# A change to a kernel

A Trainium2 kernel in Tile. Each change is traced through the code before it is run; then its result is given, and at the end why.

## The inputs

From the reference program:

~~~python
D_MODEL = 1024
BATCH = 1
SEQ = 256
DEPTH = 2
CTX_LEN = 256
GRID_W = 64
GLA_HEADS = 4
GLA_KEY = D_MODEL // 2
GLA_VAL = D_MODEL
GLA_DK = GLA_KEY // GLA_HEADS
GLA_DV = GLA_VAL // GLA_HEADS
GLA_GATE_RANK = 16
GLA_TAU = 16.0
GLA_CHUNK = 64
MLA_HEADS = D_MODEL // 128
MLA_Q_RANK = 3 * D_MODEL // 8
MLA_KV_RANK = D_MODEL // 4
MLA_NOPE = 128
MLA_ROPE = 64
MLA_V = 128
MLA_SCALE = (MLA_NOPE + MLA_ROPE) ** -0.5
ROPE_F = MLA_ROPE // 4
ROPE_BASE = 10000.0
Q_BLOCK = 128
CONV_CH = D_MODEL
CONV_WIDTH = 31
D_FF = 128 * ((8 * D_MODEL // 3 + 127) // 128)
FFN_CONV_WIDTH = 3
DN_ALPHA = (2.0 * DEPTH) ** 0.25
DN_BETA = (8.0 * DEPTH) ** -0.25
NORM_EPS = 1e-6
IN_SPLITS = (GLA_KEY, GLA_KEY, GLA_VAL, GLA_VAL, GLA_GATE_RANK, GLA_GATE_RANK,
             MLA_Q_RANK, MLA_KV_RANK, MLA_ROPE, 2 * CONV_CH, 3 * D_MODEL)
N_IN = sum(IN_SPLITS)
N_MIXERS = 4
HEAD_DIM = 64
N_HEADS = D_MODEL // HEAD_DIM
ROT_DIM = HEAD_DIM // 4
ROPE_THETA = 500000.0
N_HEADS_DIL = 8
def setup_inputs(seed=0):
    out = dict(first_inputs(seed))
    for name, value in second_inputs(seed + 1).items():
        if name != "x":
            out[name + "_2"] = value
    return out
def setup_inputs(seed=0):
    import zlib
    import numpy as np
    out = dict(_drawn_inputs(seed))
    spreads = {}
    factors = {'ctx': 7.696,
     'c_ctx': 4.781,
     'b_ada': 5.178,
     'b_in': 8.0,
     'gla_wa_f': 8.0,
     'gla_ba_f': 8.0,
     'gla_wa_b': 8.0,
     'gla_ba_b': 8.0,
     'gla_norm_g': 8.0,
     'mla_q_norm': 8.0,
     'mla_kv_norm': 8.0,
     'mla_wuq': 8.0,
     'mla_wukv': 3.214,
     'mla_wo': 2.933,
     'conv_db': 8.0,
     'conv_ln_g': 8.0,
     'conv_ln_b': 8.0,
     'ffn_db': 8.0,
     'g_ple_2': 7.563}
    for name, (base, spread) in spreads.items():
        noise = np.random.default_rng([zlib.crc32(name.encode()), seed]).standard_normal(out[name].shape)
        drawn = base * np.exp(spread * noise) if base else spread * noise
        out[name] = __import__('jax').numpy.asarray(drawn.astype(out[name].dtype))
    for name, factor in factors.items():
        out[name] = (out[name] * factor).astype(out[name].dtype)
    return out
~~~

## The kernel

This version passes the check below. Parts that the changes do not touch are left out, as marked.

~~~python
from contextlib import ExitStack
from fractions import Fraction
import numpy as np
import concourse.bass as bass
from concourse import mybir
F32 = mybir.dt.float32
F32R = mybir.dt.float32r
BF16 = mybir.dt.bfloat16
I32 = mybir.dt.int32
U8 = mybir.dt.uint8
ALU = mybir.AluOpType
AF = mybir.ActivationFunctionType
AX = mybir.AxisListType
PSUM = bass.MemoryType.PSUM
P = 128
D = 1024
NK = 8
TX = 256
T2 = 512
ALPHA = 4.0 ** 0.25
EPS = 1e-6
MLA_SCALE = 192.0 ** -0.5
FFC = 22
NEG = -1.0e30
CQ, CK, CV, CR = 0, 512, 1024, 2048
CAF, CAB, CMQ, CMKV, CMKR, CCONV, CGATE = 3072, 3088, 3104, 3488, 3744, 3808, 5856
def _fm(v):
    return np.asarray(v).reshape(-1, P).T
def _ws(w, width):
    k, m = w.shape
    return w.reshape(k // P, P, m // width, width).transpose(2, 1, 0, 3).reshape(m // width, P, -1)
def _as(w, kper, width):
    k, n = w.shape
    a = w.reshape(k // (P * kper), kper, P, n // width, width)
    return a.transpose(3, 0, 2, 1, 4).reshape(-1, P, kper * width)
def _pairs(a, b):
    k = a.shape[0]
    return np.stack([a.reshape(k, -1, P), b.reshape(k, -1, P)], axis=2).reshape(k, -1)
# ... lines 39 to 70 left out
_SMALL = {"b_in": (8928,), "conv_dw": (31, 1024), "conv_db": (1024,), "conv_ln_g": (1024,), "conv_ln_b": (1024,),
          "gla_norm_g": (1024,), "mla_q_norm": (384,), "mla_kv_norm": (256,), "ln1_g": (1024,), "ln1_b": (1024,),
          "ln2_g": (1024,), "ln2_b": (1024,), "ffn_dw": (3, 5632), "ffn_db": (5632,)}
_, OFF = _small({k: np.zeros(v, np.float32) for k, v in _SMALL.items()})
G2 = ["g_mix_pre", "g_mix_post", "g_ffn_pre", "g_ffn_post", "g_ple"]
def _consts():
# ... lines 77 to 104 left out
    c["k_lmask"] = m.reshape(P, -1)
    c["k_tri"] = np.concatenate([np.where(j >= i, -1.0, 0.0), -np.ones((P, P))], axis=1).astype(np.float32)
    c["k_sbm"] = np.concatenate([np.eye(P), np.where(j < i, 0.0, NEG)], axis=1).astype(np.float32)
    dm = np.full((P, 2, 3, TX), NEG)
# ... lines 109 to 125 left out
    def put(name, arr):
        o[name] = f(arr)
# ... lines 128 to 165 left out
    put("dv", np.concatenate([_as(wd[:, g, 2], 2, 512) for g in range(3)]))
    put("dlo", _ws(a["w_out_dil_2"][0], 256))
    for i in range(2):
        put(f"ffi{i}", _ws(a["w_ff_in_2"][i], P))
        put(f"ffo{i}", _ws(a["w_ff_out_2"][i], P))
        put(f"plg{i}", _ws(a["w_ple_gate_2"][i], P))
        put(f"ple{i}", _ws(a["w_ple_2"][i], 512))
    put("pT", np.stack([a["p_2"][i, 0].T.reshape(2, P, TX).transpose(1, 0, 2).reshape(P, 512) for i in range(2)]))
    put("g2", np.concatenate([_fm(a[n + "_2"][i]) for i in range(2) for n in G2], axis=1))
    put("pos", a["positions_2"].astype(np.int32).reshape(2, P).T)
    for k, v in _consts().items():
        put(k, v)
    return o
class Builder:
    HP = 100000
    CAT = ((1, 2), (2, 6))
    AAT = (0, 2, 4, 6)
    AM = 1
    AF = (8, 0)
    FILL = (((2, 2, 2), (2, 2, 2)), ((0, 0, 0), (0, 0, 0)))
    W2 = (4, 4)
    LP = 400
    CPM = 5
    GRP = 3
    GRO = 2
    CONVS = ((0, 1, 1, 1), (1, 1, 1, 1))
    PLB = 3
    ATB = 3
    def __init__(self, tc, I, out, dump=None, upto=None):
        self.tc, self.nc, self.I, self.out = tc, tc.nc, I, out
        self.dumps = dump or {}
        self.upto = upto
        self.n = 0
    def t(self, pool, shape, dt=F32, tag=None, bufs=None):
        self.n += 1
        kw = {}
        if bufs is not None:
            kw["bufs"] = bufs
        return pool.tile(shape, dt, name=f"{tag}_{self.n}", tag=tag, **kw)
    def chunks(self, pool, n, dt, tag, k=NK, bufs=None):
        return [self.t(pool, [P, n], dt, tag, bufs or k) for _ in range(k)]
    marks = None
    def mark(self, name):
        if self.marks is not None:
            self.marks.append((int(self.nc.get_next_instruction_name()[2:]), name))
    def dump(self, name, aps):
        if name in self.dumps:
            for c, ap in enumerate(aps):
                self.nc.gpsimd.dma_start(out=self.dumps[name][:, c, :], in_=ap)
    def tmp(self, n=512, tag="tmp", bufs=2):
        return self.t(self.tp, [P, self.tw], F32, tag, bufs)[:, :n]
    def mmps(self):
        return self.t(self.pmm, [P, 512], F32, "mm")
    def atps(self):
        return self.t(self.pat, [P, 512], F32, "at") if self.pat else self.mmps()
    def bigps(self):
        return self.t(self.pbig, [P, 1024], F32, "big")
    def col(self, n=4):
        return self.t(self.tp, [P, 8], F32, "col", 8)[:, :n]
    def split(self, hi, lo, src):
        self.nc.scalar.copy(out=hi, in_=src)
        self.nc.vector.tensor_tensor(out=lo, in0=src, in1=hi.bitcast(F32), op=ALU.subtract)
    def load(self, ap, width):
        nc = self.nc
        with self.tc.high_priority(self.HP):
            wf = self.t(self.wp, [P, 1024], F32, "wf", self.wb[0])
            nc.sync.dma_start(out=wf[:, :width], in_=ap)
            wh = self.t(self.wp, [P, 1024], F32R, "wh", self.wb[1])
            wl = self.t(self.wp, [P, 1024], F32R, "wl", self.wb[1])
            nc.scalar.copy(out=wh[:, :width], in_=wf[:, :width])
            nc.vector.tensor_tensor(out=wl[:, :width], in0=wf[:, :width], in1=wh[:, :width].bitcast(F32), op=ALU.subtract)
        return wh, wl
    def mm3(self, ps, a, b, first, last):
        mm = self.nc.tensor.matmul
        mm(ps, a[0], b[0], start=first, stop=False)
        mm(ps, a[0], b[1], start=False, stop=False)
        mm(ps, a[1], b[0], start=False, stop=last)
    def ws(self, ap, k, x, c0, c1, width=P, ps=None, k0=0, first=True, last=True):
        w = self.load(ap, k * width)
        m = min(width, P)
        outs = []
        for i in range(max(1, width // P)):
            p = ps if ps is not None else self.mmps()
            for kk in range(k):
                o = kk * width + i * P
                self.mm3(p[:m, : c1 - c0], (w[0][:, o:o + m], w[1][:, o:o + m]),
                         (x[0][k0 + kk][:, c0:c1], x[1][k0 + kk][:, c0:c1]), first and kk == 0, last and kk == k - 1)
            outs.append(p)
        return outs
    def wsg(self, aps, x, c0, c1, k=NK):
        ws = [self.load(ap, k * P) for ap in aps]
        ps = [self.mmps() for _ in aps]
        for kk in range(k):
            for p, w in zip(ps, ws):
                self.mm3(p[:, : c1 - c0], (w[0][:, kk * P:kk * P + P], w[1][:, kk * P:kk * P + P]),
                         (x[0][kk][:, c0:c1], x[1][kk][:, c0:c1]), kk == 0, kk == k - 1)
        return ps
    def wsl(self, aps, x, c0, c1, group):
        group = min(group, self.GRP)
        if group:
            yield from self.wsg(aps[:group], x, c0, c1)
        for ap in aps[group:]:
            yield self.ws(ap, NK, x, c0, c1)[0]
    def as_(self, name, base, nb, x, toks, n=512, kper=2):
        pss = [self.mmps() for _ in toks]
        for b in range(nb):
            w = self.load(self.I[name][base + b], kper * n)
            for ps, tk in zip(pss, toks):
                for kk in range(kper):
                    k = b * kper + kk
                    sl = slice(tk * P, tk * P + P)
                    self.mm3(ps[:, :n], (x[0][k][:, sl], x[1][k][:, sl]),
                             (w[0][:, kk * n:kk * n + n], w[1][:, kk * n:kk * n + n]), k == 0, k == nb * kper - 1)
        return pss
    @staticmethod
    def sub(ap, off, dims):
        return bass.AP(tensor=ap.tensor, offset=ap.offset + off, ap=[ap.ap[0]] + [list(d) for d in dims])
    def pin(self):
        return self.tc.keep_in_program_order(self.nc.scalar.preload_act_table_set("natural_log_exp_and_others"))
    def tokens(self, S, n, ones, ps, o):
        for j in range(n // P):
            self.nc.tensor.matmul(ps[:, o + j:o + j + 1], S[:, j * P:(j + 1) * P], ones, start=True, stop=True)
    def spread(self, cols, n):
        ps = self.atps()
        for j in range(n // P):
            self.nc.tensor.matmul(ps[:, j * P:(j + 1) * P], self.sub(cols, j, [[0, P]]), self.ident, start=True, stop=True)
        return ps
    def rsq(self, v, m):
        r = self.col(m)
        self.nc.gpsimd.tensor_tensor(out=r, in0=v, in1=self.mhalf[:, :m], op=ALU.pow)
        return r
    def rms_cols(self, S, n, ones):
        m = n // P
        ps = self.atps()
        self.tokens(S, n, ones, ps, 0)
        v = self.col(m)
        self.nc.vector.tensor_scalar(out=v, in0=ps[:, :m], scalar1=EPS, scalar2=None, op0=ALU.add)
        return self.rsq(v, m)
    def rms_bc(self, S, n, ones):
        return self.spread(self.rms_cols(S, n, ones), n)
    def sumsq(self, S, c, src, n, sq=None):
        nc = self.nc
        if c == 0:
            nc.scalar.activation(out=S, in_=src, func=AF.Square)
        else:
            sq = self.tmp(n, "sq") if sq is None else sq
            nc.scalar.activation(out=sq, in_=src, func=AF.Square)
            nc.vector.tensor_tensor(out=S, in0=S, in1=sq, op=ALU.add)
    def ln_start(self, pool, n):
        return [self.t(pool, [P, 512], F32, x, 1)[:, :n] for x in ("lnK", "lnS", "lnQ")]
    def ln_chunk(self, st, z, c, n, prev, sq=None):
        nc = self.nc
        K, S, Q = st
        if c == 0:
            ps = self.atps()
            nc.tensor.matmul(ps[:, :n], self.ones128, z, start=True, stop=True)
            nc.scalar.copy(out=K, in_=ps[:, :n])
        nc.vector.tensor_tensor(out=z, in0=z, in1=K, op=ALU.subtract)
        if c == 1:
            nc.vector.tensor_tensor(out=S, in0=prev, in1=z, op=ALU.add)
        elif c > 1:
            nc.vector.tensor_tensor(out=S, in0=S, in1=z, op=ALU.add)
        self.sumsq(Q, c, z, n, sq)
    def fill(self, n):
        for _ in range(n):
            self.ada_next()
    def ln_end(self, st, n, fill=(0, 0, 0)):
        nc = self.nc
        _, S, Q = st
        m = n // P
        self.fill(fill[0])
        ps = self.atps()
        self.tokens(S, n, self.one_1024, ps, 0)
        self.tokens(Q, n, self.one_1024, ps, m)
        mean = self.atps()
        nc.tensor.matmul(mean[:, :n], self.ones1024, S, start=True, stop=True)
        a, b, v = self.col(m), self.col(m), self.col(m)
        nc.vector.tensor_copy(out=a, in_=ps[:, :m])
        nc.vector.scalar_tensor_tensor(out=b, in0=a, scalar=-1.0, in1=a, op0=ALU.mult, op1=ALU.mult)
        nc.vector.scalar_tensor_tensor(out=v, in0=ps[:, m:2 * m], scalar=EPS, in1=b, op0=ALU.add, op1=ALU.add)
        r = self.rsq(v, m)
        self.fill(fill[1])
        r = self.spread(r, n)
        self.fill(fill[2])
        return mean, r
    def ln_apply(self, z, mean, r, n):
        nc = self.nc
        nc.vector.tensor_tensor(out=z, in0=z, in1=mean[:, :n], op=ALU.subtract)
        nc.vector.tensor_tensor(out=z, in0=z, in1=r[:, :n], op=ALU.mult)
    def ada_next(self):
        next(self.adas, None)
    def ada_start(self, half, pool):
        ps = self.mmps()
        for k in range(NK):
            wa = self.t(pool, [P, 1024], F32, "wa", 16)
            with self.tc.high_priority(self.HP):
                self.nc.sync.dma_start(out=wa, in_=self.I["ada0"][half, k])
            self.ada_mm(ps[:, :256], k, [wa[:, j * 256:j * 256 + 256] for j in range(4)])
        self.ada_end(ps, 2, 0, 0, half * 4)
    def ada_steps(self, l, which):
        ps = self.mmps()
        for k in range(NK):
            w = []
            for v in range(2):
                with self.tc.high_priority(self.HP):
                    wf = self.t(self.wp, [P, 1024], F32, "wf", self.wb[0])
                    self.nc.sync.dma_start(out=wf, in_=self.I["ada"][l, which + v, k])
                w += [wf[:, 0:512], wf[:, 512:1024]]
            self.ada_mm(ps, k, w)
            if k < NK - 1:
                yield
        self.ada_end(ps, 4, l, which, 0)
        yield
    def ada_mm(self, ps, k, w):
        for j in range(4):
            self.nc.tensor.matmul(ps[j * 32:j * 32 + 32], self.cf[:, k, :], w[j], start=k == 0, stop=k == NK - 1, skip_group_check=True)
    def ada_end(self, ps, nm, l, which, c0):
        nc = self.nc
        ms = self.tmp(nm * P, "sq")
        nc.scalar.copy(out=ms, in_=ps[:, :nm * P])
        pt = self.atps()
        for m in range(nm):
            nc.tensor.matmul(self.sub(pt, 2 * m, [[2 * nm, 4], [1, 2]]), ms[:, m * P:(m + 1) * P], self.sel, start=True, stop=True)
        for v in range(2):
            dst = self.mod[l][:, which + v, c0:c0 + 2 * nm, :]
            src = pt[:, v * 4 * nm:(v + 1) * 4 * nm].rearrange("p (c s) -> p c s", s=2)
            bias = self.sub(self.bada, l * 48 + (which + v) * 8 + c0, [[1, 2 * nm], [0, 2]])
            nc.vector.scalar_tensor_tensor(out=dst, in0=src, scalar=1.0 if which + v in (1, 4) else 0.0, in1=bias, op0=ALU.add, op1=ALU.add)
    def modcol(self, l, which, c, s):
        return self.mod[l][:, which, c, s:s + 1]
    def sm(self, l, name, c=0):
        o = OFF[name] + c
        return self.small[l][:, o:o + 1]
    def fold(self, l, which, lg, g, b):
        nc = self.nc
        f = self.t(self.cp, [P, 2, NK, 2], F32, "fold", 2)
        sc, sh = self.mod[l][:, which + 1], self.mod[l][:, which]
        gg = self.sub(self.small[lg], OFF[g], [[1, NK], [0, 2]])
        bb = self.sub(self.small[lg], OFF[b], [[1, NK], [0, 2]])
        nc.vector.tensor_tensor(out=f[:, 0], in0=sc, in1=gg, op=ALU.mult)
        nc.vector.tensor_tensor(out=f[:, 1], in0=sc, in1=bb, op=ALU.mult)
        nc.vector.tensor_tensor(out=f[:, 1], in0=f[:, 1], in1=sh, op=ALU.add)
        return f
    def affine(self, hi, lo, src, scale, bias, streams):
        nc = self.nc
        n = TX * streams
        v = self.tmp(n)
        for s in range(streams):
            sl = slice(s * TX, s * TX + TX)
            nc.scalar.activation(out=v[:, sl], in_=src[:, sl], func=AF.Identity, scale=scale(s), bias=bias(s))
        self.split(hi[:, :n], lo[:, :n], v)
    def conv_proj(self, l, h, cv, st, c, streams):
        nc = self.nc
        n = TX * streams
        pa = self.ws(self.I[f"wconv{l}"][2 * c], NK, h, 0, n)[0]
        yield
        self.mark(f"conv{l}")
        pg = self.ws(self.I[f"wconv{l}"][2 * c + 1], NK, h, 0, n)[0]
        sg = self.tmp(n, "ffu", 3)
        nc.scalar.activation(out=sg, in_=pg[:, :n], func=AF.Sigmoid, bias=self.sm(l, "b_conv", 8 + c), scale=1.0)
        u = self.t(self.cvp, [P, 512], F32, "cvu", 1)[:, :n]
        nc.vector.scalar_tensor_tensor(out=u, in0=pa[:, :n], scalar=self.sm(l, "b_conv", c), in1=sg, op0=ALU.add, op1=ALU.mult)
        yield u
    def conv_taps(self, l, u, cv, st, c, streams):
        nc = self.nc
        n = TX * streams
        y = cv[c]
        nc.vector.tensor_scalar(out=y, in0=u, scalar1=self.sm(l, "dw", c * 31 + 15), scalar2=self.sm(l, "db", c), op0=ALU.mult, op1=ALU.add)
        y2 = y.rearrange("p (s t) -> p s t", t=TX)
        u2 = u.rearrange("p (s t) -> p s t", t=TX)
        for k in range(31):
            d = k - 15
            if d == 0:
                continue
            lo, hi = max(0, -d), TX - max(0, d)
            nc.vector.scalar_tensor_tensor(out=y2[:, :, lo:hi], in0=u2[:, :, lo + d:hi + d], scalar=self.sm(l, "dw", c * 31 + k),
                                           in1=y2[:, :, lo:hi], op0=ALU.mult, op1=ALU.add)
        self.ln_chunk(st, y, c, n, cv[0], u)
    def conv_post(self, l, cv, st, streams):
        nc = self.nc
        n = TX * streams
        mean, r = self.ln_end(st, n)
        for c in range(NK):
            self.ln_apply(cv[c], mean, r, n)
        for c in range(NK):
            nc.scalar.activation(out=cv[c], in_=cv[c], func=AF.Silu, scale=self.sm(l, "cg", c), bias=self.sm(l, "cb", c))
    def gla_v(self, l, h, hd):
        nc = self.nc
        bv = self.tmp(256, "ffu", 3)
        nc.sync.dma_start(out=bv, in_=self.I[f"bv{l}"][:, hd * 256:hd * 256 + 256])
        v = self.t(self.gp, [P, 4, 256], F32, "v", 2)
        pss = [self.mmps() for _ in range(2)]
        for b in range(2):
            w = self.load(self.I[f"wv{l}"][hd * 2 + b], 1024)
            for tk in range(4):
                ps = pss[tk // 2][:, tk % 2 * 256:tk % 2 * 256 + 256]
                for kk in range(4):
                    k = b * 4 + kk
                    sl = slice(tk * P, tk * P + P)
                    wk = slice(kk * 256, kk * 256 + 256)
                    terms = ((h[0], w[0]), (h[0], w[1]), (h[1], w[0]))
                    for i, (x, y) in enumerate(terms):
                        nc.tensor.matmul(ps, x[k][:, sl], y[:, wk], start=tk % 2 == 0 and k == 0 and i == 0, stop=k == 7 and i == 2, skip_group_check=True)
        for j in range(2):
            nc.vector.tensor_tensor(out=v[:, 2 * j:2 * j + 2, :], in0=pss[j].rearrange("p (a b) -> p a b", a=2), in1=self.sub(bv, 0, [[0, 2], [1, 256]]), op=ALU.add)
        return v
    def gla_r(self, l, h, r, c, n):
        ps = self.ws(self.I[f"wr{l}"][c], NK, h, 0, n)[0]
        self.nc.scalar.activation(out=r[c], in_=ps[:, :n], func=AF.Silu, bias=self.sm(l, "b_r", c), scale=1.0)
    def gla_af(self, l, h, zt):
        nc = self.nc
        ps = self.ws(self.I[f"waf{l}"][0], NK, h, 0, T2, width=32)[0]
        nc.gpsimd.memset(zt[32:33, :], 1.0)
        nc.scalar.activation(out=zt[0:32, :], in_=ps[:32, :], func=AF.Identity, bias=self.small[l][0:32, OFF["b_af"]:OFF["b_af"] + 1], scale=1.0)
    def gla_qk(self, l, hd, pq, pk, need_ctx):
        nc = self.nc
        qk = self.t(self.gp, [P, 2, T2], F32, "qk", 2)
        nq = T2 if need_ctx else TX
        nc.vector.tensor_scalar(out=qk[:, 0, :nq], in0=pq[:, :nq], scalar1=self.sm(l, "b_q", hd), scalar2=128.0 ** -0.5, op0=ALU.add, op1=ALU.mult)
        nc.scalar.activation(out=qk[:, 1, :], in_=pk, func=AF.Identity, bias=self.sm(l, "b_k", hd), scale=1.0)
        return qk
    def gla_unit(self, l, hd, s, qk, zt, wga, full, pin):
        nc = self.nc
        sl = slice(s * TX, s * TX + TX)
        tot = self.t(self.gp, [P, 3, TX], F32, "tota", 2)
        zp = self.atps()
        for d in range(2):
            nc.tensor.matmul(zp[:, d * TX:(d + 1) * TX], wga[:, d, :], zt[:, sl], start=True, stop=True)
        zc = self.tmp(512)
        nc.vector.tensor_scalar(out=zc, in0=zp, scalar1=-40.0, scalar2=None, op0=ALU.max)
        with self.tc.issue_after(pin.ins):
# ... lines 497 to 502 left out
        if full:
            q2 = self.sub(qk, s * TX, [[0, 2], [1, TX]])
            nc.vector.tensor_tensor(out=pl[:, 0:2, :], in0=q2, in1=tot[:, 0:2, :], op=ALU.mult)
        nc.scalar.copy(out=pl[:, 2:4, :], in_=self.sub(qk, T2 + s * TX, [[0, 2], [1, TX]]))
        att = None
        if full:
            att = self.t(self.gp, [P, 2, 2, P], F32, "att", self.ATB)
            dg = self.sub(att, 0, [[3 * P, 2], [1, P]])
            ps = self.atps()
            for jc in range(2):
                c = slice(s * TX + jc * P, s * TX + jc * P + P)
                nc.tensor.matmul(ps[:, jc * P:(jc + 1) * P], qk[:, 1, c], qk[:, 0, c], start=True, stop=True)
            nc.vector.tensor_tensor(out=dg, in0=ps[:, 0:TX].rearrange("p (c i) -> p c i", c=2), in1=self.sub(self.eye2, 0, [[0, 2], [1, P]]), op=ALU.mult)
        for lv in range(8):
# ... lines 517 to 520 left out
            if full:
                ps = self.atps()
                if lv < 7:
                    ki = self.t(self.gp, [P, TX], F32, "ki", 2)
                    nc.scalar.copy(out=self.sub(ki, 0, [[2 * w, nb], [w, 2], [1, w]]), in_=kv)
                for jc in range(2):
                    if lv < 7:
# ... lines 528 to 550 left out
    def gla_units(self, l, hd, qk, zt, need_ctx):
        wga = self.t(self.gp, [33, 2, P], F32, "wga", 2)
        self.nc.sync.dma_start(out=wga, in_=self.I[f"wga{l}"][hd])
        pin = self.pin()
        c = self.gla_unit(l, hd, 1, qk, zt, wga, need_ctx, pin)
        x = self.gla_unit(l, hd, 0, qk, zt, wga, True, pin)
        return c, x
    def gla_finish(self, l, hd, units, v, r, need_ctx):
# ... lines 559 to 566 left out
        nc.scalar.copy(out=kt, in_=tp.rearrange("p (a b) -> p a b", a=4))
# ... lines 568 to 571 left out
        st = self.t(self.gp, [P, 2, 256], F32, "st", 1)
        nc.scalar.copy(out=st, in_=sp.rearrange("p (d e) -> p d e", d=2))
        n = T2 if need_ctx else TX
        po = []
        S = self.tmp(n, "S", 1)
# ... lines 577 to 593 left out
    def rope(self, x, perm, cos, sin):
        nc = self.nc
        ps = self.atps()
        nc.tensor.matmul(ps[:, :TX], perm, x, start=True, stop=True)
        u = self.tmp(TX)
        nc.vector.tensor_tensor(out=u, in0=ps[:, :TX], in1=sin, op=ALU.mult)
        nc.vector.tensor_tensor(out=x, in0=x, in1=cos, op=ALU.mult)
        nc.vector.tensor_tensor(out=x, in0=x, in1=u, op=ALU.add)
    def mla_latents(self, l, h, lat, lo, hi, pool=None):
# ... lines 603 to 605 left out
        ones, g = (self.one_384, "mqg") if q else (self.one_256, "mkg")
        us = []
        S = self.t(pool, [P, n], F32, "lS") if pool else self.tmp(n, "S", 1)
# ... lines 609 to 619 left out
    def mla_kr(self, l, h, kr):
        ps = self.ws(self.I[f"wmla{l}"][5], NK, h, 0, T2)[0]
        self.nc.scalar.activation(out=kr, in_=ps, func=AF.Identity, bias=self.sm(l, "b_mla", 5), scale=1.0)
        self.rope(kr[:, 0:TX], self.perm, self.axial[:, 0:TX], self.axial[:, TX:T2])
# ... lines 624 to 649 left out
        ps = self.ws(self.I[f"wuqr{l}"][p], 3, ql, 0, nq)[0]
        nc.scalar.copy(out=qr[:, :nq], in_=ps[:, :nq])
# ... lines 652 to 659 left out
    def mla_probs(self, pr_, kr, u):
        nc = self.nc
        e, s, qc = u
        (qns, qr), (kns, _) = pr_
        es = slice(e * 64, e * 64 + 64)
        k0, nk = (0, T2) if s == 0 else (TX, TX)
        q = slice(s * TX + qc * P, s * TX + qc * P + P)
        sc = self.atps()[:, :nk]
        nc.tensor.matmul(sc, qns[e][:, q], kns[e][:, k0:k0 + nk], start=True, stop=False)
        nc.tensor.matmul(sc, qr[es, q], kr[es, k0:k0 + nk], start=False, stop=True)
        return self.softmax(sc, nk, MLA_SCALE)
    def mla_values(self, pr_, p, u, pr, st, y, nq):
# ... lines 672 to 675 left out
        kc = nk // P
        if s == 0 and qc == 0:
            st["o"] = self.mmps()
        if qc == 0:
            st["pt"] = self.t(self.ap, [P, 4, TX], F32, "pt", 2)
        o, pt = st["o"], st["pt"]
        tp = self.atps()
        for c in range(kc):
            nc.tensor.transpose(tp[:, c * P:(c + 1) * P], pr[:, c * P:(c + 1) * P], self.ident)
        nc.vector.tensor_copy(out=pt[:, :kc, qc * P:(qc + 1) * P], in_=tp[:, :nk].rearrange("p (c i) -> p c i", i=P))
        if qc == 1:
            for c in range(kc):
                nc.tensor.matmul(o[:, s * TX:(s + 1) * TX], v[:, k0 // P + c, e * P:(e + 1) * P], pt[:, c, :], start=c == 0, stop=c == kc - 1)
            if s == nq // TX - 1:
                nc.scalar.copy(out=y[2 * p + e], in_=o[:, :nq])
    def mla(self, l, lat, kr, y, conv):
        nq = T2 if l == 0 else TX
        units = [(e, s, qc) for e in range(2) for s in range(nq // TX) for qc in range(2)]
        wait, st = [], {}
        def flush(n):
            while len(wait) > n:
                self.mla_values(*wait.pop(0), st, y, nq)
        for p in range(4):
# ... lines 699 to 702 left out
            for i, u in enumerate(units):
                pr = self.mla_probs(pr_, kr, u)
                flush(1)
                wait.append((pr_, p, u, pr))
                if l == 0 and i in self.AAT:
                    self.ada_next()
                if i in self.CAT[len(units) // 8]:
                    conv(self.CONVS[1][p])
                    self.mark(f"mla{l}")
        self.mark(f"mla{l}")
        flush(0)
    def softmax(self, sc, n, scale):
        nc = self.nc
        st = self.col(4)
        nc.vector.tensor_reduce(out=st[:, 0:1], in_=sc, axis=AX.X, op=ALU.max)
        nc.vector.tensor_scalar(out=st[:, 1:2], in0=st[:, 0:1], scalar1=-scale, scalar2=None, op0=ALU.mult)
        pr = self.tmp(n, "ffu", 3)
        nc.scalar.activation(out=pr, in_=sc, func=AF.Exp, bias=st[:, 1:2], scale=scale, accum_out=st[:, 2:3])
        nc.vector.reciprocal(out=st[:, 3:4], in_=st[:, 2:3])
        nc.vector.tensor_scalar(out=pr, in0=pr, scalar1=st[:, 3:4], scalar2=None, op0=ALU.mult)
        return pr
    def merge(self, l, b, name, h, y, mg, n, first, hook):
        nc = self.nc
        for m in range(NK):
            pg = self.ws(self.I[f"wgate{l}"][b * 8 + m], NK, h, 0, n)[0]
            sg = self.tmp(n)
            nc.scalar.activation(out=sg, in_=pg[:, :n], func=AF.Sigmoid, bias=self.sm(l, "b_gate", b * 8 + m), scale=1.0)
            hook(m)
            if l == 0 and m < self.AM:
                self.ada_next()
            pw = self.ws(self.I[f"{name}{l}"][m], NK, y, 0, n)[0]
            if first:
                nc.vector.tensor_tensor(out=mg[m], in0=pw[:, :n], in1=sg, op=ALU.mult)
            else:
                nc.vector.tensor_tensor(out=sg, in0=pw[:, :n], in1=sg, op=ALU.mult)
                nc.vector.tensor_tensor(out=mg[m], in0=mg[m], in1=sg, op=ALU.add)
    def splitall(self, pool, src, n):
        hi = self.chunks(pool, n, F32R, "yh", bufs=11)
        lo = self.chunks(pool, n, F32R, "yl", bufs=11)
        for c in range(NK):
            self.split(hi[c], lo[c], src[c])
        return hi, lo
    def gated(self, l, ps, c, which, streams):
        u = self.tmp(TX * streams)
        for s in range(streams):
            sl = slice(s * TX, s * TX + TX)
            self.nc.scalar.activation(out=u[:, sl], in_=ps[:, sl], func=AF.Identity, scale=self.modcol(l, which, c, s))
        return u
    def layer(self, l, x_src, h):
        nc, tc = self.nc, self.tc
        ns = 2 if l == 0 else 1
        n = TX * ns
        ctx = l == 0
        lp = ExitStack()
        yp = lp.enter_context(tc.tile_pool(name=f"y{l}", bufs=1))
        sm = self.t(yp, [P, self.I["small"].shape[2]], F32, "small")
        nc.sync.dma_start(out=sm, in_=self.I["small"][l])
        self.small[l] = sm
        cv = self.chunks(yp, n, F32, "M")
        r = self.chunks(yp, n, F32, "R")
        cs = ExitStack()
        self.cvp = cs.enter_context(tc.tile_pool(name=f"cv{l}", bufs=1, side="right"))
        cst = self.ln_start(self.tp, n)
        left = list(range(NK))
        def conv_steps():
            for c in left:
                self.mark(f"conv{l}")
                for u in self.conv_proj(l, h, cv, cst, c, ns):
                    if u is None:
                        yield
                with tc.high_priority(-self.LP):
                    self.conv_taps(l, u, cv, cst, c, ns)
                yield
        steps = conv_steps()
        def conv(n=2):
            for _ in range(n):
                next(steps, None)
        lq = ExitStack()
        lk = ExitStack()
        kp = lk.enter_context(tc.tile_pool(name=f"kv{l}", bufs=1, side="right"))
        lat = [[None] * 3 + self.chunks(kp, T2, F32R, f"lat{x}", 2) for x in "hl"]
        kr = self.t(kp, [P, T2], F32, "kr")
        with tc.tile_pool(name=f"gla{l}", bufs=1) as self.gp:
# ... lines 786 to 789 left out
            def qk(hd):
                self.mark(f"glap{l}")
                pq = self.ws(self.I[f"wqk{l}"][2 * hd], NK, h, 0, nq)[0]
                pk = self.ws(self.I[f"wqk{l}"][2 * hd + 1], NK, h, 0, T2)[0]
                return self.gla_qk(l, hd, pq, pk, ctx)
            def units(hd, q):
                self.mark(f"gla{l}")
                return self.gla_units(l, hd, q, zt, ctx)
            def vv(hd):
                self.mark(f"glap{l}")
                return self.gla_v(l, h, hd)
            def fin(hd, u, v):
                self.mark(f"glaf{l}")
                self.gla_finish(l, hd, u, v, r, ctx)
            def rr(*cs_):
                self.mark(f"glap{l}")
                for c in cs_:
                    self.gla_r(l, h, r, c, n)
# ... lines 808 to 823 left out
        ys = lq.enter_context(tc.tile_pool(name=f"ym{l}", bufs=1))
        ym = self.chunks(ys, n, F32, "ym")
        with tc.tile_pool(name=f"lat{l}", bufs=1) as ap:
# ... lines 827 to 830 left out
            with tc.tile_pool(name=f"ls{l}", bufs=1) as sp:
                self.mla_latents(l, h, lat, 0, 3, sp)
            with tc.tile_pool(name=f"mla{l}", bufs=1) as self.ap:
# ... lines 834 to 836 left out
        ysp = lq.enter_context(tc.tile_pool(name=f"ys{l}", bufs=1))
# ... lines 838 to 841 left out
        def convs(m):
            if m % 3 == 1:
                conv()
                self.mark(f"mergeg{l}")
        def post(m):
            if m == self.CPM:
                self.mark(f"convpost{l}")
                self.conv_post(l, cv, cst, ns)
                self.mark(f"mergem{l}")
        self.merge(l, 0, "wo_gla", h, y, mg, n, True, convs)
        self.mark(f"splitm{l}")
        y = self.splitall(ysp, ym, n)
        self.mark(f"mergem{l}")
        self.merge(l, 1, "wo_mla", h, y, mg, n, False, post)
        self.dump(f"yconv{l}", cv)
        cs.close()
        self.mark(f"splitc{l}")
        y = self.splitall(ysp, cv, n)
        self.mark(f"mergec{l}")
        self.merge(l, 2, "wo_conv", h, y, mg, n, False, lambda m: None)
        self.mark(f"wout{l}")
        y = self.splitall(ysp, mg, n)
        z = self.chunks(yp, n, F32, "R")
        st = self.ln_start(self.tp, n)
        for c, ps in enumerate(self.wsl([self.I[f"wout{l}"][c] for c in range(NK)], y, 0, n, 4)):
            u = self.gated(l, ps, c, 2, ns)
            nc.vector.scalar_tensor_tensor(out=z[c], in0=x_src(c), scalar=ALPHA, in1=u, op0=ALU.mult, op1=ALU.add)
            self.ln_chunk(st, z[c], c, n, z[0])
        lq.close()
        if l == 1:
            self.xs.close()
        self.mark(f"ln1_{l}")
        mean, rs = self.ln_end(st, n, self.FILL[l][0])
        f = self.fold(l, 3, l, "l1g", "l1b")
        h2 = self.new_h()
        for c in range(NK):
            self.ln_apply(z[c], mean, rs, n)
            self.affine(h2[0][c], h2[1][c], z[c], lambda s: f[:, 0, c, s:s + 1], lambda s: f[:, 1, c, s:s + 1], ns)
        for c in range(NK):
            nc.scalar.activation(out=z[c], in_=z[c], func=AF.Identity, scale=self.sm(l, "l1g", c), bias=self.sm(l, "l1b", c))
        self.dump(f"x1_{l}", z)
        zz = self.chunks(yp, n, F32, "M")
        st = self.ln_start(self.tp, n)
        step = 8 if l == 0 else 11
        with tc.tile_pool(name=f"ff{l}", bufs=1) as fp:
            parts = [(a, min(a + step, FFC)) for a in range(0, FFC, step)]
            hid = {}
            def up(i):
                a, b = parts[i]
                k = b - a
                hd = (self.chunks(fp, n, F32R, "fh", k, 2 * step), self.chunks(fp, n, F32R, "fl", k, 2 * step))
                hid[i] = hd
                gen = self.wsl([self.I[f"wup{l}"][j] for j in range(2 * a, 2 * b)], h2, 0, n, 4 if i == 0 else 0)
                for j in range(a, b):
                    uv = []
                    for q in range(2):
                        ps = next(gen)
                        if l == 0 and j % 8 < self.AF[0] and q:
                            self.ada_next()
                        c = q * 22 + j
                        u = self.tmp(n, "ffu", 3)
                        nc.scalar.activation(out=u, in_=ps[:, :n], func=AF.Identity, scale=self.sm(l, "fdw", c * 3 + 1), bias=self.sm(l, "fdb", c))
                        u2 = u.rearrange("p (s t) -> p s t", t=TX)
                        p2 = ps[:, :n].rearrange("p (s t) -> p s t", t=TX)
                        for k, o, i0 in ((0, slice(1, TX), slice(0, TX - 1)), (2, slice(0, TX - 1), slice(1, TX))):
                            nc.vector.scalar_tensor_tensor(out=u2[:, :, o], in0=p2[:, :, i0], scalar=self.sm(l, "fdw", c * 3 + k),
                                                           in1=u2[:, :, o], op0=ALU.mult, op1=ALU.add)
                        uv.append(u)
                    nc.scalar.activation(out=uv[0], in_=uv[0], func=AF.Silu)
                    nc.vector.tensor_tensor(out=uv[1], in0=uv[0], in1=uv[1], op=ALU.mult)
                    self.split(hd[0][j - a], hd[1][j - a], uv[1])
            def down(i):
                a, b = parts[i]
                for c in range(NK):
                    ps = self.mmps()
                    for k0 in range(a, b, 8):
                        k1 = min(k0 + 8, b)
                        self.ws(self.I[f"wdn{l}"][c][:, k0 * P:k1 * P], k1 - k0, hid[i], 0, n, ps=ps, k0=k0 - a, first=k0 == a, last=k1 == b)
                    if l == 0 and c < self.AF[1]:
                        self.ada_next()
                    u = self.gated(l, ps, c, 5, ns)
                    if i == 0:
                        nc.vector.scalar_tensor_tensor(out=zz[c], in0=z[c], scalar=ALPHA, in1=u, op0=ALU.mult, op1=ALU.add)
                    else:
                        nc.vector.tensor_tensor(out=zz[c], in0=zz[c], in1=u, op=ALU.add)
                    if i == len(parts) - 1:
                        self.ln_chunk(st, zz[c], c, n, zz[0])
            self.mark(f"ffn{l}")
            up(0)
            for i in range(len(parts)):
                if i + 1 < len(parts):
                    up(i + 1)
                down(i)
        self.mark(f"ln2_{l}")
        mean, rs = self.ln_end(st, n, self.FILL[l][1])
        xs = self.xs if l == 0 else self.es
        xp = xs.enter_context(tc.tile_pool(name=f"x{l}", bufs=1, side="right"))
        out_x = self.chunks(xp, TX, F32, "x")
        h3 = None
        if l == 0:
            f = self.fold(1, 0, 0, "l2g", "l2b")
            h3 = self.new_h()
            for c in range(NK):
                self.ln_apply(zz[c], mean, rs, n)
                self.affine(h3[0][c], h3[1][c], zz[c], lambda s: f[:, 0, c, s:s + 1], lambda s: f[:, 1, c, s:s + 1], 2)
            for c in range(NK):
                nc.scalar.activation(out=out_x[c], in_=zz[c][:, :TX], func=AF.Identity, scale=self.sm(l, "l2g", c), bias=self.sm(l, "l2b", c))
        else:
            self.hp, self.hw = self.es.enter_context(tc.tile_pool(name="u", bufs=1, side="right")), TX
            u, S = h3 = self.new_h(), self.stat()
            for c in range(NK):
                self.ln_apply(zz[c], mean, rs, n)
                nc.scalar.activation(out=out_x[c], in_=zz[c], func=AF.Identity, scale=self.sm(l, "l2g", c), bias=self.sm(l, "l2b", c))
                self.enter(out_x, 0, S, u, c)
        self.dump(f"x2_{l}", out_x)
        lp.close()
        return h3, out_x
    def gcol(self, g, c):
        return self.g2[:, g * 8 + c:g * 8 + c + 1]
    def enter(self, hx, g, S, u, c):
        nc = self.nc
        nc.scalar.activation(out=u[0][c], in_=hx[c], func=AF.Copy, scale=self.gcol(g, c))
        nc.vector.scalar_tensor_tensor(out=u[1][c], in0=hx[c], scalar=self.gcol(g, c), in1=u[0][c].bitcast(F32), op0=ALU.mult, op1=ALU.subtract)
        self.sumsq(S, c, hx[c], TX)
    def factor(self, S):
        cols = self.rms_cols(S, TX, self.one_1024)
        ps = self.spread(cols, TX)
        r = self.t(self.tp, [P, TX], F32, "fac", 1)
        self.nc.scalar.copy(out=r, in_=ps[:, :TX])
        return cols, r
    def post(self, hx, g, yt, rs, c):
        nc = self.nc
        u = yt[c]
        nc.vector.scalar_tensor_tensor(out=u, in0=u, scalar=self.gcol(g, c), in1=rs[:, :TX], op0=ALU.mult, op1=ALU.mult)
        nc.vector.tensor_tensor(out=hx[c], in0=hx[c], in1=u, op=ALU.add)
    def take(self, yt, c, ps, S, scale=None):
        nc = self.nc
        if scale is None:
            nc.scalar.copy(out=yt[c], in_=ps[:, :TX])
        else:
            nc.vector.tensor_tensor(out=yt[c], in0=ps[:, :TX], in1=scale, op=ALU.mult)
        self.sumsq(S, c, yt[c], TX)
    def new_h(self):
        k = NK if self.hw == T2 else 2 * NK
        return self.chunks(self.hp, self.hw, F32R, "hh", bufs=k), self.chunks(self.hp, self.hw, F32R, "hl", bufs=k)
    def stat(self):
        return self.t(self.hp, [P, TX], F32, "S2", 2)
    def sb_mixer(self, u, o, S):
# ... lines 990 to 993 left out
        def qk(c):
            nonlocal fac
            q = self.t(self.mp, [P, TX], F32, "sq_", 3)
            k = self.t(self.mp, [P, TX], F32, "sk_", 3)
            pq = next(gen)
            if fac is None:
                fac = self.factor(S)
            nc.vector.scalar_tensor_tensor(out=q, in0=pq[:, :TX], scalar=0.125, in1=fac[1], op0=ALU.mult, op1=ALU.mult)
            nc.vector.tensor_tensor(out=k, in0=next(gen)[:, :TX], in1=fac[1], op=ALU.mult)
            return q, k
        def scores(q, k):
            n = TX + P
            zz = self.bigps()
            z = zz.rearrange("p (e t) -> p e t", e=2)
            for e in range(2):
                nc.tensor.matmul(self.sub(zz, e * 512, [[TX, 2], [1, P]]), self.sbm[:, 0:P], self.sub(self.sbm, P, [[0, 2], [1, P]]),
                                 start=True, stop=False, skip_group_check=True)
            for e in range(2):
                es = slice(e * 64, e * 64 + 64)
# ... lines 1013 to 1029 left out
        def values(c, a):
            po = self.atps()
            for kc in range(2):
                for e in range(2):
                    es = slice(e * 64, e * 64 + 64)
                    vs = slice(c * P + e * 64, c * P + e * 64 + 64)
                    if kc == 0:
                        nc.tensor.matmul(po[es, 0:TX], v[:, 0, vs], a[:, e, 0:TX], start=True, stop=False, skip_group_check=True)
                    else:
                        nc.tensor.matmul(po[es, P:TX], v[:, 1, vs], a[:, e, TX:TX + P], start=False, stop=True, skip_group_check=True)
            self.split(o[0][c], o[1][c], po[:, :TX])
        q0 = qk(0)
        pin = self.pin()
        prev = [(0, scores(*q0)), (1, scores(*qk(1)))]
# ... lines 1044 to 1052 left out
    def angles(self):
        nc = self.nc
        V = nc.vector
        with self.tc.tile_pool(name="ang", bufs=1) as p:
# ... lines 1057 to 1111 left out
        def proj(qk, j):
            nonlocal fac
            x = qk[:, j // 2, j % 2, :]
            ps = next(gen)
            if fac is None:
                fac = self.factor(S)
            if j % 2 == 0:
                nc.vector.scalar_tensor_tensor(out=x, in0=ps[:, :TX], scalar=0.125, in1=fac[1], op0=ALU.mult, op1=ALU.mult)
            else:
                nc.vector.tensor_tensor(out=x, in0=ps[:, :TX], in1=fac[1], op=ALU.mult)
            self.rope(x, self.dperm, cos, sin)
# ... lines 1123 to 1185 left out
    def block2(self, i, hx, u, S):
        nc, tc = self.nc, self.tc
        gi = i * 5
        I = self.I
        with tc.tile_pool(name=f"b{i}", bufs=1) as bp:
# ... lines 1191 to 1194 left out
            ob = op.enter_context(tc.tile_pool(name=f"o{i}", bufs=1))
# ... lines 1196 to 1202 left out
            with tc.tile_pool(name=f"m{i}", bufs=1) as self.mp:
# ... lines 1204 to 1228 left out
            with tc.tile_pool(name=f"f{i}", bufs=1) as fp:
# ... lines 1230 to 1277 left out
    def build(self):
# ... lines 1279 to 1281 left out
        pool = lambda name, **k: es.enter_context(tc.tile_pool(name=name, bufs=1, **k))
        cp = self.cp = pool("const")
        self.pmm = es.enter_context(tc.tile_pool(name="pmm", bufs=4, space=PSUM))
        pat = ExitStack()
        self.pat = pat.enter_context(tc.tile_pool(name="pat", bufs=4, space=PSUM))
        hs = ExitStack()
        self.wp, self.wb = hs.enter_context(tc.tile_pool(name="w", bufs=1)), (4, 3)
        self.hp, self.hw = hs.enter_context(tc.tile_pool(name="h", bufs=1)), T2
        self.tp, self.tw = hs.enter_context(tc.tile_pool(name="tp", bufs=1)), T2
        def const(name, dt, key):
            a = I[key]
            tl = self.t(cp, list(a.shape), dt, name)
            if dt in (U8, BF16):
                with tc.tile_pool(name=f"{name}_f", bufs=1) as fp:
                    tf = self.t(fp, list(a.shape), F32, name)
                    nc.sync.dma_start(out=tf, in_=a)
                    nc.vector.tensor_copy(out=tl, in_=tf)
            else:
                nc.sync.dma_start(out=tl, in_=a)
            return tl
        def ones(rows, cols, v, name):
            tl = self.t(cp, [rows, cols], F32, name)
            nc.gpsimd.memset(tl, v)
            return tl
# ... lines 1306 to 1311 left out
        self.one_1024 = ones(P, 1, 1.0 / 1024, "one_1024")
        self.one_384 = ones(P, 1, 1.0 / 384, "one_384")
        self.one_256 = ones(P, 1, 1.0 / 256, "one_256")
        self.ones1024 = ones(P, P, 1.0 / 1024, "ones1024")
        self.ones128 = ones(P, P, 1.0 / 128, "ones128")
# ... lines 1317 to 1327 left out
        with tc.tile_pool(name="start", bufs=1, side="right") as sp:
            def half(i):
                self.ada_start(i, sp)
                for c in range(i * 4, i * 4 + 4):
                    x = self.t(sp, [P, T2], F32, "x", 8)
                    with tc.high_priority(self.HP):
                        nc.sync.dma_start(out=x, in_=I["xT"][c])
                    self.affine(h[0][c], h[1][c], x, lambda s: self.modcol(0, 1, c, s), lambda s: self.modcol(0, 0, c, s), 2)
            half(0)
            half(1)
        def xt(c):
            x = self.tmp(T2, "ffu", 3)
            nc.sync.dma_start(out=x, in_=I["xT"][c])
            return x
# ... lines 1342 to 1358 left out
        (u, S), hx2 = self.layer(1, lambda c: hx[c], h)
# ... lines 1360 to 1379 left out
        self.pbig = es.enter_context(tc.tile_pool(name="pbig", bufs=2, space=PSUM))
# ... lines 1381 to 1383 left out
def kernel(**inputs):
# ... lines 1385 to 1389 left out
    ins = {n: nc.dram_tensor(n, a.shape, mybir.dt.from_np(a.dtype), kind="ExternalInput").ap() for n, a in arrays.items()}
    out = nc.dram_tensor("out", (P, NK, TX), F32, kind="ExternalOutput").ap()
# ... lines 1392 to 1397 left out
~~~

## The check

Each version is built for the chip and then run in the instruction-level simulator with its race detector on. The run must end, and the outputs must be finite and agree with the reference within bounds. A version can fail by a data race, a semaphore race, a deadlock, NaN or inf, wrong values, a read of memory that it has not written, or a refusal by the build. The simulator fills memory that was never written with NaN and refuses most reads of bytes that still belong to an earlier tile. Tile gives a tile its slot at its first write; tiles of one tag take their slots in the order in which the code first writes them, while other ready work may be reordered; a deadlock over slots is found when the kernel is built.

## Change 1, to the kernel above

~~~diff
--- before.py
+++ after.py
@@ -181,8 +181,8 @@
     CAT = ((1, 2), (2, 6))
     AAT = (0, 2, 4, 6)
     AM = 1
-    AF = (8, 0)
-    FILL = (((2, 2, 2), (2, 2, 2)), ((0, 0, 0), (0, 0, 0)))
+    AF = (6, 0)
+    FILL = (((2, 0, 0), (2, 0, 0)), ((0, 0, 0), (0, 0, 0)))
     W2 = (4, 4)
     LP = 400
     CPM = 5
@@ -282,9 +282,9 @@
         return bass.AP(tensor=ap.tensor, offset=ap.offset + off, ap=[ap.ap[0]] + [list(d) for d in dims])
     def pin(self):
         return self.tc.keep_in_program_order(self.nc.scalar.preload_act_table_set("natural_log_exp_and_others"))
-    def tokens(self, S, n, ones, ps, o):
+    def tokens(self, S, n, ones, ps, first=True, last=True):
         for j in range(n // P):
-            self.nc.tensor.matmul(ps[:, o + j:o + j + 1], S[:, j * P:(j + 1) * P], ones, start=True, stop=True)
+            self.nc.tensor.matmul(ps[:, j:j + 1], S[:, j * P:(j + 1) * P], ones, start=first and j == 0, stop=last, skip_group_check=True)
     def spread(self, cols, n):
         ps = self.atps()
         for j in range(n // P):
@@ -297,7 +297,7 @@
     def rms_cols(self, S, n, ones):
         m = n // P
         ps = self.atps()
-        self.tokens(S, n, ones, ps, 0)
+        self.tokens(S, n, ones, ps)
         v = self.col(m)
         self.nc.vector.tensor_scalar(out=v, in0=ps[:, :m], scalar1=EPS, scalar2=None, op0=ALU.add)
         return self.rsq(v, m)
@@ -313,14 +313,21 @@
             nc.vector.tensor_tensor(out=S, in0=S, in1=sq, op=ALU.add)
     def ln_start(self, pool, n):
         return [self.t(pool, [P, 512], F32, x, 1)[:, :n] for x in ("lnK", "lnS", "lnQ")]
-    def ln_chunk(self, st, z, c, n, prev, sq=None):
-        nc = self.nc
-        K, S, Q = st
-        if c == 0:
-            ps = self.atps()
-            nc.tensor.matmul(ps[:, :n], self.ones128, z, start=True, stop=True)
-            nc.scalar.copy(out=K, in_=ps[:, :n])
-        nc.vector.tensor_tensor(out=z, in0=z, in1=K, op=ALU.subtract)
+    def ln_shift(self, st, z, n):
+        nc = self.nc
+        ps = self.atps()
+        nc.tensor.matmul(ps[:, :n], self.ones128, z, start=True, stop=True)
+        nc.scalar.copy(out=st[0], in_=ps[:, :n])
+    def ln_off(self, st, z):
+        self.nc.vector.tensor_tensor(out=z, in0=z, in1=st[0], op=ALU.subtract)
+    def ln_sums(self, st, z, c, n, prev, sq=None):
+        nc = self.nc
+        K, S, Q = st[:3]
+        if c == NK - 1:
+            sq = self.tmp(n, "sq") if sq is None else sq
+            nc.scalar.activation(out=sq, in_=z, func=AF.Square)
+            st += [z, sq]
+            return
         if c == 1:
             nc.vector.tensor_tensor(out=S, in0=prev, in1=z, op=ALU.add)
         elif c > 1:
@@ -331,18 +338,20 @@
             self.ada_next()
     def ln_end(self, st, n, fill=(0, 0, 0)):
         nc = self.nc
-        _, S, Q = st
+        _, S, Q, z, sq = st
         m = n // P
         self.fill(fill[0])
-        ps = self.atps()
-        self.tokens(S, n, self.one_1024, ps, 0)
-        self.tokens(Q, n, self.one_1024, ps, m)
+        pss, psq = self.atps(), self.atps()
+        self.tokens(S, n, self.one_1024, pss, True, False)
+        self.tokens(Q, n, self.one_1024, psq, True, False)
+        self.tokens(z, n, self.one_1024, pss, False, True)
+        self.tokens(sq, n, self.one_1024, psq, False, True)
         mean = self.atps()
-        nc.tensor.matmul(mean[:, :n], self.ones1024, S, start=True, stop=True)
-        a, b, v = self.col(m), self.col(m), self.col(m)
-        nc.vector.tensor_copy(out=a, in_=ps[:, :m])
-        nc.vector.scalar_tensor_tensor(out=b, in0=a, scalar=-1.0, in1=a, op0=ALU.mult, op1=ALU.mult)
-        nc.vector.scalar_tensor_tensor(out=v, in0=ps[:, m:2 * m], scalar=EPS, in1=b, op0=ALU.add, op1=ALU.add)
+        nc.tensor.matmul(mean[:, :n], self.ones1024, S, start=True, stop=False)
+        nc.tensor.matmul(mean[:, :n], self.ones1024, z, start=False, stop=True)
+        b, v = self.col(m), self.col(m)
+        nc.scalar.activation(out=b, in_=pss[:, :m], func=AF.Square)
+        nc.vector.scalar_tensor_tensor(out=v, in0=psq[:, :m], scalar=EPS, in1=b, op0=ALU.add, op1=ALU.subtract)
         r = self.rsq(v, m)
         self.fill(fill[1])
         r = self.spread(r, n)
@@ -440,7 +449,10 @@
             lo, hi = max(0, -d), TX - max(0, d)
             nc.vector.scalar_tensor_tensor(out=y2[:, :, lo:hi], in0=u2[:, :, lo + d:hi + d], scalar=self.sm(l, "dw", c * 31 + k),
                                            in1=y2[:, :, lo:hi], op0=ALU.mult, op1=ALU.add)
-        self.ln_chunk(st, y, c, n, cv[0], u)
+        if c == 0:
+            self.ln_shift(st, y, n)
+        self.ln_off(st, y)
+        self.ln_sums(st, y, c, n, cv[0], u)
     def conv_post(self, l, cv, st, streams):
         nc = self.nc
         n = TX * streams
@@ -748,6 +760,10 @@
             sl = slice(s * TX, s * TX + TX)
             self.nc.scalar.activation(out=u[:, sl], in_=ps[:, sl], func=AF.Identity, scale=self.modcol(l, which, c, s))
         return u
+    def resid(self, l, z, ps, c, which, streams):
+        for s in range(streams):
+            sl = slice(s * TX, s * TX + TX)
+            self.nc.vector.scalar_tensor_tensor(out=z[c][:, sl], in0=ps[:, sl], scalar=self.modcol(l, which, c, s), in1=z[c][:, sl], op0=ALU.mult, op1=ALU.add)
     def layer(self, l, x_src, h):
         nc, tc = self.nc, self.tc
         ns = 2 if l == 0 else 1
@@ -864,9 +880,15 @@
         z = self.chunks(yp, n, F32, "R")
         st = self.ln_start(self.tp, n)
         for c, ps in enumerate(self.wsl([self.I[f"wout{l}"][c] for c in range(NK)], y, 0, n, 4)):
-            u = self.gated(l, ps, c, 2, ns)
-            nc.vector.scalar_tensor_tensor(out=z[c], in0=x_src(c), scalar=ALPHA, in1=u, op0=ALU.mult, op1=ALU.add)
-            self.ln_chunk(st, z[c], c, n, z[0])
+            if c == 0:
+                nc.vector.tensor_scalar(out=z[0], in0=x_src(0), scalar1=ALPHA, scalar2=None, op0=ALU.mult)
+            self.resid(l, z, ps, c, 2, ns)
+            if c == 0:
+                self.ln_shift(st, z[0], n)
+                self.ln_off(st, z[0])
+                for e in range(1, NK):
+                    nc.vector.scalar_tensor_tensor(out=z[e], in0=x_src(e), scalar=ALPHA, in1=st[0], op0=ALU.mult, op1=ALU.subtract)
+            self.ln_sums(st, z[c], c, n, z[0])
         lq.close()
         if l == 1:
             self.xs.close()
@@ -919,13 +941,19 @@
                         self.ws(self.I[f"wdn{l}"][c][:, k0 * P:k1 * P], k1 - k0, hid[i], 0, n, ps=ps, k0=k0 - a, first=k0 == a, last=k1 == b)
                     if l == 0 and c < self.AF[1]:
                         self.ada_next()
-                    u = self.gated(l, ps, c, 5, ns)
                     if i == 0:
+                        u = self.gated(l, ps, c, 5, ns)
                         nc.vector.scalar_tensor_tensor(out=zz[c], in0=z[c], scalar=ALPHA, in1=u, op0=ALU.mult, op1=ALU.add)
+                    elif i < len(parts) - 1:
+                        u = self.gated(l, ps, c, 5, ns)
+                        nc.vector.tensor_tensor(out=zz[c], in0=zz[c], in1=u, op=ALU.add)
                     else:
-                        nc.vector.tensor_tensor(out=zz[c], in0=zz[c], in1=u, op=ALU.add)
-                    if i == len(parts) - 1:
-                        self.ln_chunk(st, zz[c], c, n, zz[0])
+                        self.resid(l, zz, ps, c, 5, ns)
+                        if c == 0:
+                            self.ln_shift(st, zz[0], n)
+                            for e in range(NK):
+                                self.ln_off(st, zz[e])
+                        self.ln_sums(st, zz[c], c, n, zz[0])
             self.mark(f"ffn{l}")
             up(0)
             for i in range(len(parts)):
~~~

### Trace

1. The hunks in the diff's order.
- Constants: `AF` 8 to 6, and `FILL[0]` drops from six steps to two at each of two places. This touches the number of `ada_next` calls and how long an "mm" bank is held.
- `tokens`: loses the offset and gains `first`/`last`. `start` is set only for j == 0, and the group check is skipped.
- `rms_cols`: call adapted.
- `ln_chunk` splits into `ln_shift`, `ln_off` and `ln_sums`. The last chunk is appended to `st` with its square instead of being added.
- `ln_end`: two statistics banks, mean in two matmuls, Square on ScalarE.
- `conv_taps`: calls the three parts.
- `resid`: new, with PSUM read by VectorE into `z`.
- wout loop: `z[1..7]` are preset to ALPHA*x - K.
- - `down`: the last part uses `resid`, and at c == 0 K is then subtracted from all eight `zz`.

2. Are all modulations still produced? `ada_steps` yields seven times for k < 7 and once after `ada_end`, so one pair costs 8 calls. `ada_start` makes layer 0's vectors 0 and 1. The remaining pairs, if they follow in order, are (0,2), (0,4), (1,0), (1,2), (1,4), which is 40 calls.
Calls in layer 0: `AAT` gives 4 x 4 = 16, and the three merges with `AM` = 1 give 3, so 19. `FILL` at ln1 gives 2, so 21. In `up`, j%8 < 6 over 0..21 holds for 6+6+6 = 18, so 39. `FILL` at ln2 gives 2, so 41. That covers 40.
By need: vector 2 at wout needs call 8 and has 19. `fold(l,3)` needs vectors 3 and 4, call 16, and has 21. `fold(1,0)` needs call 24 and has 41. The generator order sits in left-out build lines; the printed counts agree with this order.

3. "mm" banks: 4 in all. At wout the ada pair in progress holds one (call 19 is the third of its pair), and `wsg` takes min(4, GRP) = 3. That makes 4, with no `ada_next` inside `wsg`. In `up(0)` calls 22, 23 and 24 finish the pair at j = 2. Call 25 at j = 3 takes a new bank when the group's three tiles have already been consumed. In `down`, the ada tile at call 39 holds one bank and each chunk uses one more. No cycle forms.

4. `tokens` under the written-bits. For `pss`, n = 512: the j=0 matmul has start=True. Its output spans 128 partitions, so per the Trainium skill's PSUM page the bits of the whole 2 KiB bank on all four quadrants clear, and then column 0 is set. Columns 1, 2, 3 with start=False find clear bits and overwrite. The second call on `z` has first=False, finds bits 0..3 set and adds. `psq` is a separate tile in its own bank, so its start cannot clear those of `pss`.
Could j=1 on S be placed before j=0, letting the later clear lose it? All j matmuls of a first call read one S, written by one full-width VectorE or ScalarE instruction, plus the same `ones`. They write one bank of one tile, for which Tile gives two TensorE instructions queue order, and j=0 is the tile's first write in the code, which takes the slot. Only the `z` matmuls depend on the separate stream halves of `resid`, and those carry no start. Each writes a column that the S matmul of that column wrote, an overlap that Tile orders. MATMULs complete in program order on TensorE, as the skill's TensorE page states.
`rms_cols` uses one call, m columns: first cleared, then overwritten. Good.

5. `ln_end` arithmetic. S holds chunks 0..6 and Q their squares; `z` and `sq` are chunk 7. c=0: `sumsq` writes Q. c=1: S = z0 + z1, Q += square. c=6: the same. c=7: return after `st += [z, sq]`, which extends the caller's list in place. The unpack of five names then fits. Each list comes from a fresh `ln_start` and reaches c=7 once. The variance is `psq + EPS - b` with b = mean squared, equal to the old form. The mean is S with start, then z without start over the same columns, so it adds. One PSUM input per VectorE instruction, b being SBUF: legal. ScalarE reads `pss` and writes SBUF: legal.

6. "at" banks: 4. `pss`, `psq`, `mean`, then `spread`'s tile is the fourth. `fill[1]` and `fill[2]` are zero, so no `pt` joins. `fill[0]` runs before `pss`; its `pt` at call 40 is consumed by `ada_end`. `ln_apply` releases `mean` and `r` with no further bank needed. This fits in four.

7. Does a held `sq` jam its tag? Tag "sq" has 2 slots. At ln2 the c=7 square holds one, and `ada_end`'s `ms` at call 40 takes the slot of the c=6 square, already added into Q. In the convolution `sq` is `u`, tag "cvu" with one slot. The last chunk is the tag's last user, and `cs.close()` comes after the merge that runs `conv_post`. The Square over `u` follows the taps that read `u`, a write-after-read that Tile tracks. The list `left` is printed as `range(NK)`, so 7 is last.

8. wout. c=0: `z[0]` = ALPHA*x0, written before `resid` reads it. `resid` adds gate*ps for streams 0 and 1. `ln_shift` writes K, `ln_off` subtracts it. Then e = 1..7 writes `z[e]` = ALPHA*x(e) - K. c=1, a middle trip c=4 and c=7 add gate*ps to a written tile. Result: ALPHA*x + gate*ps - K, as before.
For layer 0 `x_src(e)` takes "ffu", 3 slots. Each is read by its own instruction at once, and e=4 waits for e=1, which waits only for K. K needs wout's first group, whose matmuls need no "ffu". `z` uses tag "R", whose earlier users all precede the wout loop in code. For layer 1, widths are 256 on `z`, K and `hx`, and `xs` closes after the reads.

9. `down`. Layer 0 parts are (0,8), (8,16), (16,22). i=0 initialises all `zz`, i=1 adds, and i=2 at c=0 adds, shifts, and subtracts K from all eight; c=1..7 then add their products. Layer 1 has two parts, so the middle branch never runs. Every `zz[e]` was written by i=0 before `ln_off` reads it, and K leaves each chunk exactly once. The old lnS and lnQ tiles were last read at ln1 and the old lnK in the wout loop, before the new first writes.

10. Readers and overwrites. `ln_apply(z[7])` overwrites `z` after the token and mean matmuls read it; Tile derives that wait. `gated` keeps callers with i < last. A left-out caller of `tokens` with an old integer offset cannot be judged; all printed callers agree.

11. Weighing: no fault is found on the printed lines. The riskiest new access is the accumulation of `z` onto token columns whose bank was cleared only once. It is closed by `start=first and j == 0` together with separate `pss` and `psq` tiles. The four "at" banks suffice. The forecast is that the version passes, with leftover doubt in unseen callers and in the order of the token matmuls.

Verdict before the run: it passes the check (chance of passing: 86 in 100).

### Result

The version passed the check.

## Why change 1 passed

A near version read memory that it had not written, or went out of bounds:

~~~text
RuntimeError: Attempt to read data for sbuf tensor mod1_12_94 (id: 17) accessed memory that's uninitialized
~~~

From that version to this one:

~~~diff
--- before.py
+++ after.py
@@ -182,5 +182,5 @@
     AAT = (0, 2, 4, 6)
     AM = 1
-    AF = (5, 0)
+    AF = (6, 0)
     FILL = (((2, 0, 0), (2, 0, 0)), ((0, 0, 0), (0, 0, 0)))
     W2 = (4, 4)
~~~

The tightest point is the count of `ada_next` calls. In `ada_steps` a pair of vectors is written only by `self.ada_end(ps, 4, l, which, 0)` on its eighth call. The five pairs after `ada_start` therefore need 40 calls.

Layer 0 makes 16 through `AAT` and 3 through `AM`. It makes 2 at the first `FILL`, 18 through `j % 8 < self.AF[0]` with `AF = (6, 0)`, and 2 at the last `FILL`. That is 41. Layer 1 makes none, since its fills are zero and every other printed call is tied to `l == 0`.

With `AF = (5, 0)` the middle term is 15 and the total 38. The fifth pair has then run only six of its eight calls, and its `ada_end` never comes. The message names `mod1`, layer 1's modulation tile, read while partly unwritten. The likely pair is vectors 4 and 5, read first in layer 1 by `fold(l, 3, ...)` through `self.mod[l][:, which + 1]`. The creation order of the pairs is not printed.

The rule comes from the code's counts and the message. Separately, the new token sums hold because `start=first and j == 0` clears each bank's bits once and later writes overwrite or add, as the Trainium skill's PSUM page states.

The trace in hindsight. Step 2 decided it, with 41 calls against 40. The near version's 38 calls and its `mod1` message agree with that count. It assumed the order of the pairs, which sits in left-out build lines, and said so; the run supports layer 1's pair coming last. Step 11's doubts, unseen callers and the order of the token matmuls, showed no fault in the passing simulator run; chip behaviour was not run. Step 11 named the token accumulation as riskiest, while the margin of one call in step 2 was the narrower place.

To carry over. When a change cuts how often a step generator is advanced, count every call on the path against the calls needed for its last write, and compare that with the first reader of each tile it fills.
